# Earlier, per-quarter publication of the expert indices, a split first take on GpSimd, and the key and value clears moved from VectorE to GpSimd

A Trainium2 kernel in raw Bass, reviewed for correctness before it was run.

## The reference

~~~python
import math
import jax, jax.numpy as jnp
from jax import lax
import numpy as np
D_MODEL = 1024
BATCH = 1
SEQ = 1024
DEPTH = 1
CHUNK = 64
D_MIX = D_MODEL
SB_HEADS = 8
SB_HEAD_DIM = 64
D_SB = SB_HEADS * SB_HEAD_DIM
CONV_GROUPS = 8
D_CONV = D_MIX - D_SB
CONV_WIDTH = 3
Q_BLOCK = 128
D_IN_PROJ = 3 * D_SB + 3 * D_CONV
PEER_HEADS = 8
N_KEYS = 128
N_EXPERTS = N_KEYS * N_KEYS
D_KEY = 256
D_HALF = D_KEY // 2
TOPK_HALF = 16
TOPK = 16
TOKEN_BLOCK = 128
EPS = 1e-6
kernel_name = "hymba_stickbreak_shortconv_peer_block"
def _rmsnorm(x, g):
    x32 = x.astype(jnp.float32)
    inv = lax.rsqrt(jnp.mean(x32 * x32, axis=-1, keepdims=True) + EPS)
    return (x32 * inv).astype(x.dtype) * g
def _stick_breaking(q, k, v):
    seq = q.shape[2]
    scale = 1.0 / math.sqrt(q.shape[-1])
    outs = []
    for i in range(seq // Q_BLOCK):
        q0 = i * Q_BLOCK
        kv_len = q0 + Q_BLOCK
        qb = q[:, :, q0:kv_len].astype(jnp.float32)
        kb = k[:, :, :kv_len].astype(jnp.float32)
        vb = v[:, :, :kv_len]
        z = jnp.einsum('bhqd,bhkd->bhqk', qb, kb) * scale
        t_pos = q0 + jnp.arange(Q_BLOCK)
        s_pos = jnp.arange(kv_len)
        mask = s_pos[None, :] < t_pos[:, None]
        log_beta = jax.nn.log_sigmoid(z)
        log_1m = jnp.where(mask, jax.nn.log_sigmoid(-z), 0.0)
        log_stick = lax.cumsum(log_1m, axis=3, reverse=True) - log_1m
        a = jnp.where(mask, jnp.exp(log_beta + log_stick), 0.0)
        outs.append(jnp.einsum('bhqk,bhkd->bhqd', a.astype(vb.dtype), vb))
    return jnp.concatenate(outs, axis=2)
def _short_conv(xc, b_gate, c_gate, conv_w):
    seq = xc.shape[1]
    u = c_gate * xc
    up = jnp.pad(u, ((0, 0), (CONV_WIDTH - 1, 0), (0, 0)))
    y = sum(conv_w[w] * up[:, w:w + seq] for w in range(CONV_WIDTH))
    return b_gate * y
def _peer(h, w_q, sub_keys, expert_u, expert_v):
    bsz, seq, d = h.shape
    tok = h.reshape(bsz * seq, d)
    q = (tok @ w_q).reshape(-1, PEER_HEADS, D_KEY)
    q1, q2 = q[..., :D_HALF], q[..., D_HALF:]
    s1 = jnp.einsum('thd,kd->thk', q1, sub_keys[0]).astype(jnp.float32)
    s2 = jnp.einsum('thd,kd->thk', q2, sub_keys[1]).astype(jnp.float32)
    v1, i1 = lax.top_k(s1, TOPK_HALF)
    v2, i2 = lax.top_k(s2, TOPK_HALF)
    cand_s = (v1[..., :, None] + v2[..., None, :]).reshape(-1, PEER_HEADS, TOPK_HALF * TOPK_HALF)
    cand_i = (i1[..., :, None] * N_KEYS + i2[..., None, :]).reshape(-1, PEER_HEADS, TOPK_HALF * TOPK_HALF)
    top_s, pos = lax.top_k(cand_s, TOPK)
    idx = jnp.take_along_axis(cand_i, pos, axis=-1)
    gate = jax.nn.softmax(top_s, axis=-1).astype(h.dtype)
    n_blk = tok.shape[0] // TOKEN_BLOCK
    xb = tok.reshape(n_blk, TOKEN_BLOCK, d)
    ib = idx.reshape(n_blk, TOKEN_BLOCK, PEER_HEADS, TOPK)
    gb = gate.reshape(n_blk, TOKEN_BLOCK, PEER_HEADS, TOPK)
    def block_fn(args):
        xt, it, gt = args
        u = expert_u[it]
        vv = expert_v[it]
        act = jax.nn.gelu(jnp.einsum('thkd,td->thk', u, xt), approximate=False)
        return jnp.einsum('thk,thkd->td', gt * act, vv)
    out = lax.map(block_fn, (xb, ib, gb))
    return out.reshape(bsz, seq, d)
def setup_inputs(seed: int = 0) -> dict:
    key = jax.random.key(seed)
    ks = jax.random.split(key, 16)
    f32 = jnp.float32
    def gain(k, n):
        return (1.0 + 0.02 * jax.random.normal(k, (DEPTH, n))).astype(f32)
    return {
        "x": jax.random.normal(ks[0], (BATCH, SEQ, D_MODEL), f32),
        "norm1_g": gain(ks[1], D_MODEL),
        "w_in": jax.random.normal(ks[2], (DEPTH, D_MODEL, D_IN_PROJ), f32) * D_MODEL ** -0.5,
        "q_norm_g": gain(ks[3], SB_HEAD_DIM),
        "k_norm_g": gain(ks[4], SB_HEAD_DIM),
        "conv_w": jax.random.normal(ks[5], (DEPTH, CONV_WIDTH, D_CONV), f32) * CONV_WIDTH ** -0.5,
        "sb_out_g": gain(ks[6], D_SB),
        "conv_out_g": gain(ks[7], D_CONV),
        "w_out": jax.random.normal(ks[8], (DEPTH, D_MIX, D_MODEL), f32) * D_MIX ** -0.5,
        "norm2_g": gain(ks[9], D_MODEL),
        "peer_w_q": jax.random.normal(ks[10], (DEPTH, D_MODEL, PEER_HEADS * D_KEY), f32) * D_MODEL ** -0.5,
        "peer_sub_keys": jax.random.normal(ks[11], (DEPTH, 2, N_KEYS, D_HALF), f32) * D_HALF ** -0.5,
        "peer_u": jax.random.normal(ks[12], (DEPTH, N_EXPERTS, D_MODEL), f32) * D_MODEL ** -0.5,
        "peer_v": jax.random.normal(ks[13], (DEPTH, N_EXPERTS, D_MODEL), f32) * 0.5,
    }
def reference(x, norm1_g, w_in, q_norm_g, k_norm_g, conv_w, sb_out_g, conv_out_g,
              w_out, norm2_g, peer_w_q, peer_sub_keys, peer_u, peer_v):
    bsz, seq, _ = x.shape
    for l in range(DEPTH):
        h = _rmsnorm(x, norm1_g[l])
        proj = h @ w_in[l]
        q, k, v, xc, b_gate, c_gate = jnp.split(
            proj, [D_SB, 2 * D_SB, 3 * D_SB, 3 * D_SB + D_CONV, 3 * D_SB + 2 * D_CONV], axis=-1)
        q = _rmsnorm(q.reshape(bsz, seq, SB_HEADS, SB_HEAD_DIM), q_norm_g[l]).transpose(0, 2, 1, 3)
        k = _rmsnorm(k.reshape(bsz, seq, SB_HEADS, SB_HEAD_DIM), k_norm_g[l]).transpose(0, 2, 1, 3)
        v = v.reshape(bsz, seq, SB_HEADS, SB_HEAD_DIM).transpose(0, 2, 1, 3)
        sb = _stick_breaking(q, k, v).transpose(0, 2, 1, 3).reshape(bsz, seq, D_SB)
        cv = _short_conv(xc, b_gate, c_gate, conv_w[l])
        mixed = jnp.concatenate([_rmsnorm(sb, sb_out_g[l]), _rmsnorm(cv, conv_out_g[l])], axis=-1)
        x = x + mixed @ w_out[l]
        h2 = _rmsnorm(x, norm2_g[l])
        x = x + _peer(h2, peer_w_q[l], peer_sub_keys[l], peer_u[l], peer_v[l])
    return x
_drawn_inputs = setup_inputs
def setup_inputs(seed=0):
    import zlib
    import numpy as np
    out = dict(_drawn_inputs(seed))
    spreads = {}
    factors = {'q_norm_g': 11.161,
     'k_norm_g': 15.521,
     'conv_out_g': 2.81,
     'sb_out_g': 5.178,
     'norm2_g': 3.55}
    for name, (base, spread) in spreads.items():
        noise = np.random.default_rng([zlib.crc32(name.encode()), seed]).standard_normal(out[name].shape)
        drawn = base * np.exp(spread * noise) if base else spread * noise
        out[name] = __import__('jax').numpy.asarray(drawn.astype(out[name].dtype))
    for name, factor in factors.items():
        out[name] = (out[name] * factor).astype(out[name].dtype)
    return out
~~~

## The kernel before

This version passed the check below.

Parts that the change does not touch are left out, as marked.

~~~python
from contextlib import ExitStack
import concourse.bass as bass
from concourse import mybir
F32 = mybir.dt.float32
BF16 = mybir.dt.bfloat16
U32 = mybir.dt.uint32
I32 = mybir.dt.int32
ALU = mybir.AluOpType
ACT = mybir.ActivationFunctionType
AX_X = mybir.AxisListType.X
P = 128
D = 1024
S = 1024
BLOCKS = S // P
KD = D // P
HEADS = 8
DH = 64
DSB = HEADS * DH
CH = DSB // P
SCALE = DH ** -0.5
PH = 8
TOPK = 16
NKEYS = 128
PICKS = PH * TOPK
GROUP = 4
GROUPS = PICKS // GROUP
U_SLOTS = 8
V_SLOTS = 16
W_SLOTS = 4
PIECES = 48
PIECE_Q, PIECE_K, PIECE_V, PIECE_XC, PIECE_C, PIECE_B, PIECE_OUT, PIECE_PEER = 0, 4, 8, 12, 16, 20, 24, 32
EPS = 1e-6
MASKED = -1e30
TAKEN = -3e38
MAGIC = float(0x5F3759DF)
S_NORM1 = 0
S_PROJ = 2
S_QK = 4
S_CONV = 5
S_HEAD = 6
S_CONV_OUT = 14
S_SB = 15
S_OUT = 16
S_NORM2 = 17
S_PEER = 18
S_RANK = 20
S_JOIN = {22: 0, 24: 1, 25: 2, 26: 3}
S_LOOK = {24: 0, 26: 1, 27: 2, 28: 3}
S_LAST = 28
PIECES_AT = {**{S_PROJ + i: (4 * i, 4 * i + 4) for i in range(3)},
             **{S_CONV + i: (12 + 2 * i, 14 + 2 * i) for i in range(6)},
             **{S_CONV_OUT + i: (24 + 2 * i, 26 + 2 * i) for i in range(2)}, S_OUT: (28, 32),
             **{S_PEER + i: (32 + 4 * i, 36 + 4 * i) for i in range(4)}}
C_G1, C_CONV, C_GCV, C_GSB, C_GQ, C_GK, C_END = 0, 8, 20, 24, 28, 29, 30
def build(nc, x, wstream, chan, keys, norm2_g, peer_u, peer_v, out):
    with ExitStack() as ctx:
        def sb(name, shape, dt=F32):
            return ctx.enter_context(nc.sbuf_tensor(name, shape, dt))
        def ps(name, shape):
            return ctx.enter_context(nc.psum_tensor(name, shape, F32))
        def sem(name):
            return ctx.enter_context(nc.semaphore(name))
        u_ring = sb("u_ring", [P, U_SLOTS, D])
        v_ring = sb("v_ring", [P, V_SLOTS, D])
        w_ring = sb("w_ring", [P, W_SLOTS, 1024])
        kT = sb("kT", [P, CH, S])
        vals_sb = sb("vals_sb", [P, BLOCKS, DSB])
        x_next = sb("x_next", [P, D])
        x_mix = sb("x_mix", [P, D])
# ... lines 70 to 82 left out
        diag = sb("diag", [P, 2, GROUP, P])
        keysT = sb("keysT", [P, 2 * NKEYS])
        ident = sb("ident", [P, P])
        ones = sb("ones", [P, 1])
        chan_sb = sb("chan_sb", [P, C_END])
        iota_i = sb("iota_i", [P, TOPK], I32)
        iota_f = sb("iota_f", [P, TOPK])
        top_v = sb("top_v", [P, 2 * PH, TOPK])
        top_i = sb("top_i", [P, 2 * PH, TOPK], U32)
        sum_v = sb("sum_v", [P, PH, TOPK])
        sum_p = sb("sum_p", [P, PH, TOPK], U32)
        top_f = rd[:, 0:256].rearrange("p (c k) -> p c k", c=2 * PH)
        pos = rd[:, 256:512].bitcast(U32).rearrange("p (i k) -> p i k", i=2)
        pos_f = rd[:, 512:768].rearrange("p (i k) -> p i k", i=2)
        sel = rd[:, 768:1024].rearrange("p (i k) -> p i k", i=2)
        gate_e = sb("gate_e", [P, PH, TOPK])
        gate_next = sb("gate_next", [P, PH, TOPK])
        gate_mix = sb("gate_mix", [P, PICKS])
        den = sb("den", [P, PH])
        rden = sb("rden", [P, PH])
        idx_next = sb("idx_next", [P, PICKS], U32)
        idx_mix = sb("idx_mix", [P, PICKS], U32)
        idx_now = sb("idx_now", [P, 2, V_SLOTS], U32)
        ss = sb("ss", [P, 2 * HEADS])
        rs_a = sb("rs_a", [P, 2 * HEADS])
        rs_t = sb("rs_t", [P, 2 * HEADS])
        inv1 = sb("inv1", [P, 1])
        invqk = sb("invqk", [P, 2 * HEADS])
        ss2 = sb("ss2", [P, 2])
        inv2 = sb("inv2", [P, 2])
        invh = sb("invh", [P, 1])
        dots = sb("dots", [P, 2, GROUP])
        acts = sb("acts", [P, 2, GROUP])
        wgt = sb("wgt", [P, 2, GROUP])
        acc = ps("acc", [P, D])
        pz = ps("pz", [P, S])
        pt = ps("pt", [P, 1024])
        pm = ps("pm", [P, 1024])
        po = pm[:, 512:1024]
        consts_in = sem("consts_in")
        consts_set = sem("consts_set")
        iota_set = sem("iota_set")
        x_in = sem("x_in")
        residual_in = sem("residual_in")
        w_in = [sem(f"w_in{i}") for i in range(W_SLOTS)]
        piece_done = sem("piece_done")
        norm1 = sem("norm1")
        h_ready = sem("h_ready")
        h_turned = sem("h_turned")
        hT_ready = sem("hT_ready")
        qk_sq = sem("qk_sq")
        qk_norm = sem("qk_norm")
        v_kept = sem("v_kept")
        qk_turned = sem("qk_turned")
        qkT_ready = sem("qkT_ready")
        xc_kept = sem("xc_kept")
        u_ready = sem("u_ready")
        cv_raw = sem("cv_raw")
        cv_sq = sem("cv_sq")
        cvT_ready = sem("cvT_ready")
# ... lines 143 to 145 left out
        z_masked = sem("z_masked")
        beta_ready = sem("beta_ready")
        a_ready = sem("a_ready")
        a_turned = sem("a_turned")
        aT_ready = sem("aT_ready")
        av_done = sem("av_done")
        sb_kept = sem("sb_kept")
        sb_turned = sem("sb_turned")
        sbT_ready = sem("sbT_ready")
        h2_ready = sem("h2_ready")
        h2_turned = sem("h2_turned")
        h2T_ready = sem("h2T_ready")
        pq_ready = sem("pq_ready")
        s_psum = sem("s_psum")
        s_ready = sem("s_ready")
        s_ranked = sem("s_ranked")
        gate_arg = sem("gate_arg")
        gate_exp = sem("gate_exp")
        picks_ready = sem("picks_ready")
        idx_taken = sem("idx_taken")
        idx_slice = sem("idx_slice")
        h_mix_set = sem("h_mix_set")
        x_mix_set = sem("x_mix_set")
        u_in = [sem(f"u_in{i}") for i in range(U_SLOTS)]
        v_in = [sem(f"v_in{i}") for i in range(V_SLOTS)]
        dots_done = sem("dots_done")
        gelu_done = sem("gelu_done")
        wgt_ready = sem("wgt_ready")
        diag_ready = sem("diag_ready")
        group_done = sem("group_done")
        acc_free = sem("acc_free")
        x_mix_free = sem("x_mix_free")
        y_out = sem("y_out")
        passed = sem("passed")
        own_v = sem("own_v")
        def wait(eng, s, value):
            if not (isinstance(value, int) and value <= 0):
                eng.wait_ge(s, value)
        def apart(eng):
            eng.sem_inc(passed, 1)
        def keys_of(b):
            return P if isinstance(b, int) else S
        def grid(ap, n):
            return ap.rearrange("p (a b) -> p a b", a=n)
        def spread(ap, n):
            return ap.unsqueeze(2).to_broadcast([ap.shape[0], ap.shape[1], n])
        block = ctx.enter_context(nc.Block())
        @block.sync
        def _(sp):
# ... lines 195 to 197 left out
            def weights(b, pieces):
                for j in pieces:
                    if j == PIECE_OUT - W_SLOTS:
                        wait(sp, x_mix_set, b)
                        sp.dma_start(x_next[:], x[bass.ds(b * P, P), :]).then_inc(residual_in, 16)
                    wait(sp, piece_done, b * PIECES + j - W_SLOTS + 1)
                    sp.dma_start(w_ring[:, j % W_SLOTS, :], wstream[j]).then_inc(w_in[j % W_SLOTS], 16)
            def first(b):
                wait(sp, s_ranked, 4 * b)
                sp.dma_start(rb[:], x[bass.ds(b * P, P), :]).then_inc(x_in, 16)
                weights(b, range(W_SLOTS))
# ... lines 209 to 221 left out
                first(b + 1)
                store(b - 1)
            rest(BLOCKS - 1)
            store(BLOCKS - 2)
            store(BLOCKS - 1)
            sp.wait_ge(y_out, 16 * BLOCKS)
        @block.gpsimd
        def _(pool):
            nc.gpsimd.memset(ident[:], 0.0).then_inc(consts_set, 1)
            nc.gpsimd.memset(band[:], 0.0).then_inc(consts_set, 1)
            nc.gpsimd.iota(iota_i[:], [[1, TOPK]], base=0, channel_multiplier=0).then_inc(iota_set, 1)
            nc.gpsimd.memset(ones[:], 1.0).then_inc(consts_set, 1)
            pool.wait_ge(consts_set, 3)
            nc.gpsimd.affine_select(out=ident[:], in_=ident[:], compare_op=ALU.not_equal, fill=1.0, base=0,
                                    pattern=[[-1, P]], channel_multiplier=1).then_inc(consts_set, 1)
            nc.gpsimd.affine_select(out=band[:], in_=band[:], compare_op=ALU.is_gt, fill=MASKED,
                                    base=(BLOCKS - 1) * P, pattern=[[-1, S + 7 * P]],
                                    channel_multiplier=1).then_inc(consts_set, 1)
            def take(b):
                pool.wait_ge(picks_ready, b + 1)
                apart(pool)
                nc.gpsimd.tensor_copy(idx_mix[:], idx_next[:]).then_inc(idx_taken, 1)
                pool.wait_ge(idx_taken, b + 1)
                apart(pool)
            def two_rounds(b, m):
                for r in range(2):
                    first = m * 2 * V_SLOTS + r * V_SLOTS
                    nc.gpsimd.tensor_copy(idx_now[:, r, :], idx_mix[:, bass.ds(first, V_SLOTS)]).then_inc(idx_slice, 1)
                    pool.wait_ge(idx_slice, (b * (PICKS // V_SLOTS)) + 2 * m + r + 1)
                    apart(pool)
                    for g in range(V_SLOTS // GROUP):
                        n = b * GROUPS + (2 * m + r) * (V_SLOTS // GROUP) + g
                        wait(pool, dots_done, n + 1 - U_SLOTS // GROUP)
                        apart(pool)
                        for j in range(g * GROUP, (g + 1) * GROUP):
                            nc.gpsimd.indirect_dma_start(
                                out=u_ring[:, j % U_SLOTS, :], out_offset=None, in_=peer_u,
                                in_offset=bass.IndirectOffsetOnAxis(ap=idx_now[:, r, j:j + 1], axis=0),
                            ).then_inc(u_in[j % U_SLOTS], 16)
                        wait(pool, group_done, n + 1 - V_SLOTS // GROUP)
                        apart(pool)
                        for j in range(g * GROUP, (g + 1) * GROUP):
                            nc.gpsimd.indirect_dma_start(
                                out=v_ring[:, j, :], out_offset=None, in_=peer_v,
                                in_offset=bass.IndirectOffsetOnAxis(ap=idx_now[:, r, j:j + 1], axis=0),
                            ).then_inc(v_in[j], 16)
            rounds = PICKS // (2 * V_SLOTS)
            take(0)
            two_rounds(0, 0)
            with pool.Fori(1, rounds) as m:
                two_rounds(0, m)
            with pool.Fori(1, BLOCKS) as b:
                take(b)
                with pool.Fori(0, rounds) as m:
                    two_rounds(b, m)
        @block.tensor
        def _(pe):
            def piece(b, j):
                pe.wait_ge(w_in[j % W_SLOTS], 16 * (b * (PIECES // W_SLOTS) + j // W_SLOTS + 1))
                return w_ring[:, j % W_SLOTS, :]
            def product(b, j):
                w = piece(b, j)
                if j < PIECE_XC:
                    o = (pm[:, 0:512], pm[:, 512:1024], pz[:, 0:512])[j // 4]
                    terms = [(o, hT[:, k, :], w[:, (k % 2) * 512:(k % 2 + 1) * 512], k == 0, k == KD - 1)
                             for k in (2 * (j % 4), 2 * (j % 4) + 1)]
                elif PIECE_OUT <= j < PIECE_PEER:
                    o, src = ((pz, cvT), (pm, sbT))[(j - PIECE_OUT) // 4]
                    half = (j % 4) // 2
                    terms = [(o[:, half * 512:(half + 1) * 512], src[:, c, :],
                              w[:, (c % 2) * 512:(c % 2 + 1) * 512], c == 0, c == CH - 1)
                             for c in (2 * (j % 2), 2 * (j % 2) + 1)]
                else:
                    q = (j - PIECE_PEER) // 4
                    bank = 0 if j < PIECE_OUT else (q % 2) * 512
                    o = pm[:, bank + (j % 4) * P:bank + (j % 4 + 1) * P]
                    terms = [(o, w[:, k * P:(k + 1) * P], hT[:, k, :], k == 0, k == KD - 1) for k in range(KD)]
# ... lines 299 to 305 left out
            def scores(b, i):
                if i == 0:
                    pe.wait_ge(v_kept, b + 1)
                    pe.wait_ge(qkT_ready, 2 * b + 2)
                wait(pe, z_masked, b * HEADS + i)
                r = DH * (i % 2)
                for o in range(0, keys_of(b), 512):
                    mm = nc.tensor.matmul(pz[:, o:min(o + 512, keys_of(b))], qT[r:r + DH, i // 2, :],
                                          kT[r:r + DH, i // 2, o:min(o + 512, keys_of(b))],
                                          start=True, stop=True)
                mm.then_inc(z_psum, 1)
            def values(b, h):
                pe.wait_ge(aT_ready, b * HEADS + h + 1)
                tiles = keys_of(b) // P
                for t in range(tiles):
                    mm = nc.tensor.matmul(po[:, h * DH:(h + 1) * DH], rd[:, t * P:(t + 1) * P],
                                          vals_sb[:, t, h * DH:(h + 1) * DH],
                                          start=(t == 0), stop=(t == tiles - 1))
                mm.then_inc(av_done, 1)
# ... lines 325 to 344 left out
            def late(b, t):
                if t == S_NORM1 + 1:
                    pe.wait_ge(h_ready, b + 1)
                    wait(pe, h2T_ready, b)
                    turn(pt, ra, KD).then_inc(h_turned, 1)
                if S_HEAD < t <= S_HEAD + HEADS:
# ... lines 351 to 362 left out
                if t == S_NORM2:
                    pe.wait_ge(h2_ready, b + 1)
                    turn(pt, h_next, KD).then_inc(h2_turned, 1)
                if t == S_PROJ:
                    pe.wait_ge(hT_ready, b + 1)
                    wait(pe, s_ready, b * 4)
                if t == S_CONV + 2:
                    pe.wait_ge(xc_kept, b + 1)
# ... lines 371 to 386 left out
            def mix(b, n):
# ... lines 388 to 390 left out
                for j in range(GROUP):
                    k = n * GROUP + j
                    pe.wait_ge(v_in[k % V_SLOTS], 16 * (b * (PICKS // V_SLOTS) + k // V_SLOTS + 1))
                    for half in range(2):
                        mm = nc.tensor.matmul(acc[:, half * 512:(half + 1) * 512], diag[:, n % 2, j, :],
                                              v_ring[:, k % V_SLOTS, half * 512:(half + 1) * 512],
                                              start=(k == 0), stop=(k == PICKS - 1))
                mm.then_inc(group_done, 1)
            pe.wait_ge(consts_in, 48)
# ... lines 400 to 407 left out
                        mix(b - 1, t - 1)
                    late(b, t)
                mix(b - 1, GROUPS - 1)
            for n in range(GROUPS):
                mix(BLOCKS - 1, n)
        @block.scalar
        def _(act):
            copy = ACT.Copy
            def front(b, t):
                if t == S_NORM1 + 1:
                    act.wait_ge(norm1, b + 1)
                    nc.scalar.activation(ra[:, 0:D], rb[:], copy, scale=inv1[:]).then_inc(h_ready, 1)
                if t == S_QK:
                    act.wait_ge(piece_done, b * PIECES + PIECE_K + 4)
                    for i in range(2):
                        nc.scalar.activation(rc[:, i * 512:(i + 1) * 512], pm[:, i * 512:(i + 1) * 512],
                                             ACT.Square).then_inc(qk_sq, 1)
                if t == S_QK + 1:
                    act.wait_ge(qk_turned, b + 1)
                    nc.scalar.activation(qT[:], grid(pt[:, 0:512], CH), copy,
                                         scale=chan_sb[:, C_GQ:C_GQ + 1]).then_inc(qkT_ready, 1)
                    nc.scalar.activation(kT[:, :, bass.ds(b * P, P)], grid(pt[:, 512:1024], CH), copy,
                                         scale=chan_sb[:, C_GK:C_GK + 1]).then_inc(qkT_ready, 1)
                    act.wait_ge(piece_done, b * PIECES + PIECE_V + 4)
                    nc.scalar.activation(vals_sb[:, bass.ds(b, 1), :], pz[:, 0:512].unsqueeze(1),
                                         copy).then_inc(v_kept, 1)
                if t == S_CONV + 2:
                    act.wait_ge(piece_done, b * PIECES + PIECE_XC + 4)
                    nc.scalar.activation(h_next[:, 0:512], pm[:, 0:512], copy).then_inc(xc_kept, 1)
                if t == S_CONV + 6:
                    act.wait_ge(cv_raw, b + 1)
                    nc.scalar.activation(h_next[:, 512:1024], h_next[:, 0:512], ACT.Square).then_inc(cv_sq, 1)
                if S_HEAD < t <= S_HEAD + HEADS:
                    h = t - S_HEAD - 1
                    act.wait_ge(a_turned, b * HEADS + h + 1)
                    wait(act, av_done, b * HEADS + h)
                    if h == 0:
                        wait(act, s_psum, 4 * b)
                    n = keys_of(b)
                    nc.scalar.activation(rd[:, 0:n], pt[:, 0:n], copy).then_inc(aT_ready, 1)
                if S_HEAD <= t < S_HEAD + HEADS:
                    i = t - S_HEAD
                    act.wait_ge(z_masked, b * HEADS + i + 1)
                    n = keys_of(b)
                    nc.scalar.activation(rb[:, 0:n], ra[:, 0:n], ACT.Sigmoid, scale=SCALE)
                    nc.scalar.activation(rc[:, 0:n], ra[:, 0:n], ACT.Sigmoid, scale=-SCALE).then_inc(beta_ready, 1)
                if t == S_SB:
                    act.wait_ge(av_done, (b + 1) * HEADS)
                    nc.scalar.activation(rd[:, 0:512], po, copy).then_inc(sb_kept, 1)
                if t == S_NORM2 + 1:
                    act.wait_ge(h2_turned, b + 1)
                    nc.scalar.activation(hT[:], grid(pt[:], KD), copy).then_inc(h2T_ready, 1)
                if S_RANK <= t < S_RANK + 4:
                    q, o = t - S_RANK, ((t - S_RANK) % 2) * 512
                    act.wait_ge(s_psum, 4 * b + q + 1)
                    if q >= 2:
                        act.wait_ge(s_ranked, 4 * b + q - 1)
                    nc.scalar.activation(rb[:, o:o + 512], pz[:, o:o + 512], copy).then_inc(s_ready, 1)
                if S_PEER + 1 <= t < S_PEER + 5:
                    q, o = t - S_PEER - 1, ((t - S_PEER - 1) % 2) * 512
                    act.wait_ge(piece_done, b * PIECES + PIECE_PEER + 4 * (q + 1))
                    if q == 0:
                        act.wait_ge(sb_turned, b + 1)
                    nc.scalar.activation(rd[:, o:o + 512], pm[:, o:o + 512], copy).then_inc(pq_ready, 1)
                if t == S_LAST - 1:
                    act.wait_ge(gate_arg, b + 1)
                    nc.scalar.activation(gate_e[:], gate_e[:], ACT.Exp).then_inc(gate_exp, 1)
            def diagonals(b, n):
                act.wait_ge(wgt_ready, b * GROUPS + n + 1)
                if n == 0:
                    act.wait_ge(acc_free, b + 1)
                else:
                    wait(act, group_done, b * GROUPS + n - 1)
                for j in range(GROUP):
                    a = nc.scalar.activation(diag[:, n % 2, j, :], ident[:], copy, scale=wgt[:, n % 2, j:j + 1])
                a.then_inc(diag_ready, 1)
            def gelu(b, n):
                act.wait_ge(dots_done, b * GROUPS + n + 1)
                nc.scalar.activation(acts[:, n % 2, :], dots[:, n % 2, :], ACT.Gelu).then_inc(gelu_done, 1)
            def take_h(b):
                act.wait_ge(picks_ready, b + 1)
                nc.scalar.activation(h_mix[:], h_next[:], copy).then_inc(h_mix_set, 1)
            def take_gates(b):
                nc.scalar.activation(gate_mix[:], gate_next[:].rearrange("p h k -> p (h k)"),
                                     copy).then_inc(h_mix_set, 1)
            def take_residual(b):
                act.wait_ge(x_mix_free, b + 1)
                nc.scalar.activation(x_mix[:], x_next[:], copy).then_inc(x_mix_set, 1)
            act.wait_ge(consts_in, 48)
            act.wait_ge(consts_set, 5)
            for t in range(S_LAST + 1):
                front(0, t)
            take_h(0)
            take_gates(0)
            with act.Fori(1, BLOCKS) as b:
                for t in range(GROUPS):
                    if t >= 1:
                        diagonals(b - 1, t - 1)
                    front(b, t)
                    gelu(b - 1, t)
                    if t == 1:
                        take_residual(b - 1)
# ... lines 510 to 520 left out
        def _(dve):
            V = nc.vector
# ... lines 523 to 528 left out
            def inverse_root(b, o, sums, n, scale, done=None):
                a, t = rs_a[:, 0:n], rs_t[:, 0:n]
                step(V.tensor_scalar(a, sums, scale, EPS, ALU.mult, ALU.add))
                settle(b)
                step(V.tensor_scalar(o.bitcast(I32), a.bitcast(I32), 1, None, ALU.logical_shift_right))
                settle(b)
                step(V.tensor_scalar(o.bitcast(I32), o.bitcast(I32), -1.0, MAGIC, ALU.mult, ALU.add))
                settle(b)
                for i in range(4):
                    step(V.tensor_tensor(t, o, o, ALU.mult))
                    settle(b)
                    step(V.scalar_tensor_tensor(t, t, -0.5, a, ALU.mult, ALU.mult))
                    settle(b)
                    last = V.scalar_tensor_tensor(o, t, 1.5, o, ALU.add, ALU.mult)
# ... lines 543 to 549 left out
            def mask(b, i):
# ... lines 551 to 555 left out
                V.tensor_tensor(ra[:, 0:n], pz[:, 0:n], band[:, bass.ds((BLOCKS - 1 - b) * P, n)],
                                ALU.add).then_inc(z_masked, 1)
            def stick(b, i):
                n = keys_of(b)
# ... lines 560 to 562 left out
                settle(b)
                V.tensor_tensor(rb[:, 0:n - 1], rb[:, 0:n - 1], ra[:, 1:n], ALU.mult).then_inc(a_ready, 1)
            def rank(b, q):
                dve.wait_ge(s_ready, 4 * b + q + 1)
# ... lines 567 to 586 left out
            def combine(b, q, ranked):
                dve.wait_ge(s_ranked, 4 * b + ranked)
                first = top_v[:, 4 * q:4 * q + 4:2, :].unsqueeze(3).to_broadcast([P, 2, TOPK, TOPK])
                second = top_v[:, 4 * q + 1:4 * q + 4:2, :].unsqueeze(2).to_broadcast([P, 2, TOPK, TOPK])
                step(V.tensor_tensor(rc[:, 0:512].rearrange("p (h i j) -> p h i j", h=2, i=TOPK), first, second,
                                     ALU.add))
                settle(b)
                apart(dve)
# ... lines 595 to 613 left out
            def look_up(b, q):
                k0, n = 2 * q * TOPK, 2 * TOPK
                flat = sum_p[:, 2 * q:2 * q + 2, :].rearrange("p h k -> p (h k)")
                step(V.tensor_scalar(pos[:, 0, k0:k0 + n], flat, 4, None, ALU.logical_shift_right))
                step(V.tensor_scalar(pos[:, 1, k0:k0 + n], flat, 15, None, ALU.bitwise_and))
                step(V.tensor_copy(top_f[:, 4 * q:4 * q + 4, :], top_i[:, 4 * q:4 * q + 4, :]))
                settle(b)
                step(V.tensor_copy(pos_f[:, :, k0:k0 + n], pos[:, :, k0:k0 + n]))
                settle(b)
                hot = [ra[:, i * 512:(i + 1) * 512] for i in range(2)]
                for i in range(2):
                    step(V.tensor_tensor(grid(hot[i], n), iota_f[:].unsqueeze(1).to_broadcast([P, n, TOPK]),
                                         spread(pos_f[:, i, k0:k0 + n], TOPK), ALU.is_equal))
                settle(b)
                for i in range(2):
                    h = hot[i].rearrange("p (h k a) -> p h k a", h=2, a=TOPK)
                    step(V.tensor_tensor(h, h, top_f[:, 4 * q + i:4 * q + 4:2, :].unsqueeze(2)
                                         .to_broadcast([P, 2, TOPK, TOPK]), ALU.mult))
                settle(b)
                for i in range(2):
                    step(V.tensor_reduce(sel[:, i, k0:k0 + n], grid(hot[i], n), AX_X, ALU.add))
                settle(b)
            def early(b, t):
                if t == S_NORM1:
                    dve.wait_ge(x_in, 16 * (b + 1))
                    square_sum(b, rb[:], ra[:, 0:D], ss[:, 0:1])
                    settle(b)
                    inverse_root(b, inv1[:], ss[:, 0:1], 1, 1.0 / D, done=norm1)
                if t == S_PROJ:
                    dve.wait_ge(h_turned, b + 1)
                    V.tensor_tensor(hT[:], grid(pt[:], KD), spread(chan_sb[:, C_G1:C_G1 + KD], P),
                                    ALU.mult).then_inc(hT_ready, 1)
                if S_HEAD <= t < S_HEAD + HEADS:
                    mask(b, t - S_HEAD)
                if t == S_CONV + 4:
                    step(V.tensor_copy(uT[:, :, 0:2], uT[:, :, P:P + 2]))
                    settle(b)
                    dve.wait_ge(xc_kept, b + 1)
                    dve.wait_ge(piece_done, b * PIECES + PIECE_C + 4)
                    V.tensor_tensor(uT[:, :, 2:P + 2], grid(pm[:, 0:512], CH), grid(h_next[:, 0:512], CH),
                                    ALU.mult).then_inc(u_ready, 1)
                if t == S_CONV + 6:
                    dve.wait_ge(piece_done, b * PIECES + PIECE_B + 4)
                    V.tensor_tensor(grid(h_next[:, 0:512], CH), grid(pm[:, 0:512], CH),
                                    grid(h_next[:, 512:1024], CH), ALU.mult).then_inc(cv_raw, 1)
                    dve.wait_ge(cv_raw, b + 1)
                    V.tensor_tensor(cvT[:], grid(h_next[:, 0:512], CH), spread(chan_sb[:, C_GCV:C_GCV + CH], P),
                                    ALU.mult).then_inc(cvT_ready, 1)
                if t == S_CONV + 7:
                    dve.wait_ge(cv_ss, b + 1)
                    V.tensor_copy(ss2[:, 1:2], pm[:, 0:1]).then_inc(cv_ss_kept, 1)
                if t == S_OUT:
                    dve.wait_ge(sb_turned, b + 1)
                    V.tensor_tensor(sbT[:], grid(pt[:, 0:512], CH), spread(chan_sb[:, C_GSB:C_GSB + CH], P),
                                    ALU.mult).then_inc(sbT_ready, 1)
                if t == S_NORM2:
                    dve.wait_ge(residual_in, 16 * (b + 1))
                    for i, o in ((1, pz), (0, pm)):
                        dve.wait_ge(piece_done, b * PIECES + PIECE_OUT + 8 - 4 * i)
                        step(V.scalar_tensor_tensor(x_next[:], o[:], inv2[:, i:i + 1], x_next[:], ALU.mult, ALU.add))
                        settle(b)
                    square_sum(b, x_next[:], ra[:, 0:D], ss[:, 0:1])
                    settle(b)
                    inverse_root(b, invh[:], ss[:, 0:1], 1, 1.0 / D)
                    V.scalar_tensor_tensor(h_next[:], x_next[:], invh[:], g2_all[:], ALU.mult,
                                           ALU.mult).then_inc(h2_ready, 1)
                if t in S_JOIN:
                    combine(b, S_JOIN[t], min(4, t - S_RANK))
                    if S_JOIN[t] == 3:
                        V.tensor_tensor(gate_e[:], sum_v[:], sum_v[:, :, 0:1].to_broadcast([P, PH, TOPK]),
                                        ALU.subtract).then_inc(gate_arg, 1)
            def late(b, t):
                if t == S_QK:
                    dve.wait_ge(qk_sq, 2 * (b + 1))
                    step(V.tensor_reduce(ss[:], grid(rc[:], 2 * HEADS), AX_X, ALU.add))
                    settle(b)
                    inverse_root(b, invqk[:], ss[:], 2 * HEADS, 1.0 / DH)
                    for i in range(2):
                        V.tensor_tensor(grid(rb[:, i * 512:(i + 1) * 512], HEADS),
                                        grid(pm[:, i * 512:(i + 1) * 512], HEADS),
                                        spread(invqk[:, i * HEADS:(i + 1) * HEADS], DH),
                                        ALU.mult).then_inc(qk_norm, 1)
                if S_HEAD <= t < S_HEAD + HEADS:
                    stick(b, t - S_HEAD)
                if t == S_CONV + 4:
# ... lines 699 to 701 left out
                    for c in range(CH):
                        step(V.tensor_scalar(y[:, c, :], uT[:, c, 0:P], tap(0, c), None, ALU.mult))
                    for w in (1, 2):
                        settle(b)
                        for c in range(CH):
                            step(V.scalar_tensor_tensor(y[:, c, :], uT[:, c, w:w + P], tap(w, c), y[:, c, :],
                                                        ALU.mult, ALU.add))
                    settle(b)
                if t == S_SB:
                    dve.wait_ge(sb_kept, b + 1)
                    square_sum(b, rd[:, 0:512], rb[:, 0:512], ss2[:, 0:1])
                    settle(b)
                    inverse_root(b, inv2[:], ss2[:], 2, 1.0 / DSB)
                if S_RANK <= t < S_RANK + 4:
                    rank(b, t - S_RANK)
                if t in S_LOOK:
                    look_up(b, S_LOOK[t])
                if t == S_LAST:
                    dve.wait_ge(gate_exp, b + 1)
                    step(V.tensor_reduce(den[:], gate_e[:], AX_X, ALU.add))
                    settle(b)
                    step(V.reciprocal(rden[:], den[:]))
                    settle(b)
                    wait(dve, h_mix_set, 2 * b)
                    step(V.tensor_tensor(gate_next[:], gate_e[:], spread(rden[:], TOPK), ALU.mult))
                    wait(dve, idx_taken, b)
                    V.scalar_tensor_tensor(idx_next[:], sel[:, 0, :], float(NKEYS), sel[:, 1, :], ALU.mult,
                                           ALU.add).then_inc(picks_ready, 1)
            def weights(b, n):
                dve.wait_ge(gelu_done, b * GROUPS + n + 1)
                if n == 0:
                    dve.wait_ge(h_mix_set, 2 * b + 2)
                V.tensor_tensor(wgt[:, n % 2, :], acts[:, n % 2, :], gate_mix[:, n * GROUP:(n + 1) * GROUP],
                                ALU.mult).then_inc(wgt_ready, 1)
            def dot(b, n):
                for j in range(GROUP):
                    k = n * GROUP + j
                    dve.wait_ge(u_in[k % U_SLOTS], 16 * (b * (PICKS // U_SLOTS) + k // U_SLOTS + 1))
                    u = u_ring[:, k % U_SLOTS, :]
                    d = V.tensor_tensor_reduce(u, u, h_mix[:], 1.0, 0.0, ALU.mult, ALU.add,
                                               dots[:, n % 2, j:j + 1])
                d.then_inc(dots_done, 1)
            def finish(b):
                dve.wait_ge(group_done, (b + 1) * GROUPS)
                dve.wait_ge(x_mix_set, b + 1)
                V.tensor_tensor(x_mix[:], acc[:], x_mix[:], ALU.add).then_inc(acc_free, 1)
            dve.sem_inc(acc_free, 1)
            step(V.memset(uT[:], 0.0))
            step(V.memset(kT[:], 0.0))
            step(V.memset(vals_sb[:], 0.0))
            dve.wait_ge(iota_set, 1)
            step(V.tensor_copy(iota_f[:], iota_i[:]))
            settle(0)
            set_up = count["here"]
            dve.wait_ge(consts_in, 48)
            dve.wait_ge(consts_set, 5)
            for t in range(S_LAST + 1):
                early(0, t)
                late(0, t)
            count["front"] = count["here"] - set_up
            dve.wait_ge(h_mix_set, 1)
            dot(0, 0)
            with dve.Fori(1, BLOCKS) as b:
                count["here"] = set_up
                for t in range(GROUPS):
                    if t >= 1:
                        weights(b - 1, t - 1)
                    early(b, t)
# ... lines 770 to 781 left out
def kernel(x, norm1_g, w_in, q_norm_g, k_norm_g, conv_w, sb_out_g, conv_out_g, w_out, norm2_g, peer_w_q,
# ... lines 783 to 814 left out
    ins = [nc.dram_tensor(k, v.shape, F32, kind="ExternalInput").ap() for k, v in arrays.items()]
    out = nc.dram_tensor("y_out_dram", (S, D), F32, kind="ExternalOutput").ap()
# ... lines 817 to 820 left out
~~~

## The change

The change shortens the serial start of the kernel. Each `look_up` now writes its own 32 columns of `idx_next` and signals `idx_ready`. For the first block, GpSimd can therefore begin the gathers of two rounds after one quarter, taking the other three quarters afterwards. The single `picks_ready` signal becomes `idx_ready` and `gates_ready`, and the copy into `h_mix` waits only for the transpose of `h_next`. The zeroing of `kT` and `vals_sb` moves to GpSimd behind a new semaphore, `keys_cleared`.

~~~diff
--- before.py
+++ after.py
@@ -44,9 +44,9 @@
 S_NORM2 = 17
 S_PEER = 18
 S_RANK = 20
 S_JOIN = {22: 0, 24: 1, 25: 2, 26: 3}
-S_LOOK = {24: 0, 26: 1, 27: 2, 28: 3}
+S_LOOK = {23: 0, 25: 1, 27: 2, 28: 3}
 S_LAST = 28
 PIECES_AT = {**{S_PROJ + i: (4 * i, 4 * i + 4) for i in range(3)},
              **{S_CONV + i: (12 + 2 * i, 14 + 2 * i) for i in range(6)},
              **{S_CONV_OUT + i: (24 + 2 * i, 26 + 2 * i) for i in range(2)}, S_OUT: (28, 32),
@@ -120,8 +120,9 @@
         pm = ps("pm", [P, 1024])
         po = pm[:, 512:1024]
         consts_in = sem("consts_in")
         consts_set = sem("consts_set")
+        keys_cleared = sem("keys_cleared")
         iota_set = sem("iota_set")
         x_in = sem("x_in")
         residual_in = sem("residual_in")
         w_in = [sem(f"w_in{i}") for i in range(W_SLOTS)]
@@ -160,9 +161,10 @@
         s_ready = sem("s_ready")
         s_ranked = sem("s_ranked")
         gate_arg = sem("gate_arg")
         gate_exp = sem("gate_exp")
-        picks_ready = sem("picks_ready")
+        idx_ready = sem("idx_ready")
+        gates_ready = sem("gates_ready")
         idx_taken = sem("idx_taken")
         idx_slice = sem("idx_slice")
         h_mix_set = sem("h_mix_set")
         x_mix_set = sem("x_mix_set")
@@ -236,13 +238,15 @@
                                     pattern=[[-1, P]], channel_multiplier=1).then_inc(consts_set, 1)
             nc.gpsimd.affine_select(out=band[:], in_=band[:], compare_op=ALU.is_gt, fill=MASKED,
                                     base=(BLOCKS - 1) * P, pattern=[[-1, S + 7 * P]],
                                     channel_multiplier=1).then_inc(consts_set, 1)
-            def take(b):
-                pool.wait_ge(picks_ready, b + 1)
+            nc.gpsimd.memset(kT[:], 0.0).then_inc(keys_cleared, 1)
+            nc.gpsimd.memset(vals_sb[:], 0.0).then_inc(keys_cleared, 1)
+            def take(b, begin=0, end=PICKS):
+                pool.wait_ge(idx_ready, 4 * b + end * 4 // PICKS)
                 apart(pool)
-                nc.gpsimd.tensor_copy(idx_mix[:], idx_next[:]).then_inc(idx_taken, 1)
-                pool.wait_ge(idx_taken, b + 1)
+                nc.gpsimd.tensor_copy(idx_mix[:, begin:end], idx_next[:, begin:end]).then_inc(idx_taken, 1)
+                pool.wait_ge(idx_taken, b + 1 if begin == 0 and end < PICKS else b + 2)
                 apart(pool)
             def two_rounds(b, m):
                 for r in range(2):
                     first = m * 2 * V_SLOTS + r * V_SLOTS
@@ -265,10 +269,11 @@
                                 out=v_ring[:, j, :], out_offset=None, in_=peer_v,
                                 in_offset=bass.IndirectOffsetOnAxis(ap=idx_now[:, r, j:j + 1], axis=0),
                             ).then_inc(v_in[j], 16)
             rounds = PICKS // (2 * V_SLOTS)
-            take(0)
+            take(0, 0, 2 * V_SLOTS)
             two_rounds(0, 0)
+            take(0, 2 * V_SLOTS, PICKS)
             with pool.Fori(1, rounds) as m:
                 two_rounds(0, m)
             with pool.Fori(1, BLOCKS) as b:
                 take(b)
@@ -422,8 +427,10 @@
                     for i in range(2):
                         nc.scalar.activation(rc[:, i * 512:(i + 1) * 512], pm[:, i * 512:(i + 1) * 512],
                                              ACT.Square).then_inc(qk_sq, 1)
                 if t == S_QK + 1:
+                    if isinstance(b, int):
+                        act.wait_ge(keys_cleared, 2)
                     act.wait_ge(qk_turned, b + 1)
                     nc.scalar.activation(qT[:], grid(pt[:, 0:512], CH), copy,
                                          scale=chan_sb[:, C_GQ:C_GQ + 1]).then_inc(qkT_ready, 1)
                     nc.scalar.activation(kT[:, :, bass.ds(b * P, P)], grid(pt[:, 512:1024], CH), copy,
@@ -484,11 +491,12 @@
             def gelu(b, n):
                 act.wait_ge(dots_done, b * GROUPS + n + 1)
                 nc.scalar.activation(acts[:, n % 2, :], dots[:, n % 2, :], ACT.Gelu).then_inc(gelu_done, 1)
             def take_h(b):
-                act.wait_ge(picks_ready, b + 1)
+                act.wait_ge(h2_turned, b + 1)
                 nc.scalar.activation(h_mix[:], h_next[:], copy).then_inc(h_mix_set, 1)
             def take_gates(b):
+                act.wait_ge(gates_ready, b + 1)
                 nc.scalar.activation(gate_mix[:], gate_next[:].rearrange("p h k -> p (h k)"),
                                      copy).then_inc(h_mix_set, 1)
             def take_residual(b):
                 act.wait_ge(x_mix_free, b + 1)
@@ -632,8 +640,12 @@
                 settle(b)
                 for i in range(2):
                     step(V.tensor_reduce(sel[:, i, k0:k0 + n], grid(hot[i], n), AX_X, ALU.add))
                 settle(b)
+                if not isinstance(b, int):
+                    dve.wait_ge(idx_taken, b + 1)
+                V.scalar_tensor_tensor(idx_next[:, k0:k0 + n], sel[:, 0, k0:k0 + n], float(NKEYS),
+                                       sel[:, 1, k0:k0 + n], ALU.mult, ALU.add).then_inc(idx_ready, 1)
             def early(b, t):
                 if t == S_NORM1:
                     dve.wait_ge(x_in, 16 * (b + 1))
                     square_sum(b, rb[:], ra[:, 0:D], ss[:, 0:1])
@@ -722,12 +734,10 @@
                     settle(b)
                     step(V.reciprocal(rden[:], den[:]))
                     settle(b)
                     wait(dve, h_mix_set, 2 * b)
-                    step(V.tensor_tensor(gate_next[:], gate_e[:], spread(rden[:], TOPK), ALU.mult))
-                    wait(dve, idx_taken, b)
-                    V.scalar_tensor_tensor(idx_next[:], sel[:, 0, :], float(NKEYS), sel[:, 1, :], ALU.mult,
-                                           ALU.add).then_inc(picks_ready, 1)
+                    V.tensor_tensor(gate_next[:], gate_e[:], spread(rden[:], TOPK),
+                                    ALU.mult).then_inc(gates_ready, 1)
             def weights(b, n):
                 dve.wait_ge(gelu_done, b * GROUPS + n + 1)
                 if n == 0:
                     dve.wait_ge(h_mix_set, 2 * b + 2)
@@ -746,10 +756,8 @@
                 dve.wait_ge(x_mix_set, b + 1)
                 V.tensor_tensor(x_mix[:], acc[:], x_mix[:], ALU.add).then_inc(acc_free, 1)
             dve.sem_inc(acc_free, 1)
             step(V.memset(uT[:], 0.0))
-            step(V.memset(kT[:], 0.0))
-            step(V.memset(vals_sb[:], 0.0))
             dve.wait_ge(iota_set, 1)
             step(V.tensor_copy(iota_f[:], iota_i[:]))
             settle(0)
             set_up = count["here"]
~~~

## The check

The check is the build for the chip, then a run in the instruction-level simulator with its race detector on. The run must end, and the outputs must be finite and agree with the reference within bounds. The ways it can end:

A. it passes
B. a data race: two accesses to the same memory (SBUF, PSUM or DRAM) that nothing orders, a PSUM bank conflict among them
C. a semaphore race: a wait that different increments can meet, or an increment or clear that is not ordered with a wait and can change what the wait sees
D. deadlock or hang: instructions wait on each other for ever, whether the build finds the cycle, the simulator stops, or the run times out
E. NaN or inf turns up in an output or on the way
F. wrong values: finite, but they differ from the reference by more than the check allows
G. a read of memory that was never written or still holds another tile's data, or an access out of bounds
H. the build refuses the kernel: no space, an operand or instruction that the hardware rules do not allow, or a check of the builder such as low-precision accumulation
I. the chip stops the program with an error

## The review, before the run

**`rd` at step 23 (least trust).** The tiles `top_f`, `pos`, `pos_f` and `sel` all live in `rd`, and the first `look_up` moves from step 24 to 23. ScalarE fills `rd` with peer queries at steps 19 to 22, and TensorE reads them for the scores.

- In `late(23)`, `rank(b, 3)` comes before `look_up(b, 0)` and begins with `dve.wait_ge(s_ready, 4 * b + q + 1)`, which is 4b+4.
- ScalarE gives that count only after `act.wait_ge(s_psum, 4 * b + q + 1)`, so TensorE's last read of `rd` is finished. Safe.

**Inputs of the earlier look-ups.**
- `sum_p` for quarter 0 comes from `combine` at step 22. The ranking at 22 and 23 stands between; its body is not shown, but its dependent passes need `settle`, which covers every earlier step.
- `top_i[:, 0:4]` is covered by `combine`'s wait `s_ranked >= 4b+2`.
- Quarter 1 at step 25 follows `combine(1)` at 24. Quarters 2 and 3 keep steps 27 and 28.
- `ra` is scratch and is written only after two settles.

**`idx_next`.**
- Quarter q writes columns 32q to 32q+31, after a `settle` on the `sel` reductions.
- `take(0, 0, 32)` waits for 32*4//128 = 1 and reads exactly columns 0 to 31. `take(0, 32, 128)` waits for 4. Later takes wait for 4b+4.
- DVE may still be writing columns 32 and up during the first take; the byte ranges are disjoint.

**`idx_taken`.**
- Block 0 raises it to 1 and then 2, with waits 1 and 2. Block b raises it to b+2 and waits for b+2.
- `dve.wait_ge(idx_taken, b + 1)` therefore means `take(b-1)` is complete; for b=1 it needs 2, which is both halves. Block 0 has nothing to overwrite.

**`idx_mix`.** `two_rounds(0, 0)` reads columns 0:16 and 16:32 only, so nothing unwritten is read. The second take writes 32:128, and the Pool waits for its own completion before reading. The Trainium skill's GPSIMD engine reference says consecutive Pool instructions are no barrier between cores, and these waits respect that.

**Deadlock.**
- In block 0 DVE never waits for the Pool during the front, so stalling in `two_rounds(0, 0)` on `dots_done` is harmless.
- In trip b=1, DVE reaches the `idx_taken >= 2` wait at step 23. Earlier dots already needed groups beyond 7, so the second take has run.
- For b≥2 the take precedes every gather of that block.

**`h_mix` and gates.**
- `take_h` now waits for `h2_turned`. TensorE counts that after `h2_ready`, so the `h_next` written by DVE is visible.
- The old readers of `h_mix` are the dots of block b-1. `gelu(b-1, 31)` has waited for `dots_done >= 32b`, and it comes earlier on ScalarE.
- `take_gates` waits for `gates_ready`, the last front instruction on DVE. That restores the ordering `picks_ready` gave ScalarE for its next write of `rd`.
- DVE still waits for `h_mix_set >= 2b` before rewriting `gate_next`.

**`kT` and `vals_sb`.**
- Two Pool memsets give `keys_cleared` = 2. ScalarE waits for 2 before its first write to either.
- TensorE's full-width reads in block 1 follow through `qkT_ready` and `v_kept`. All columns are zeroed.

**Step counts.** The Trainium skill's VectorE page warns that a same-engine read after write needs a semaphore, so the `own_v` arithmetic matters. Two set-up steps and one front step are gone. `count` derives both, and the traced front and loop bodies lose the same step. The new index write is not a step in either.

**Resources and numerics.** There are two more semaphores on balance, and no new memory. The index formula is the same, sliced. Operands and dtypes are otherwise unchanged.

Omitted lines could still name `picks_ready`, but each visible producer and consumer was replaced.

Chances: A 88%, B 4%, C 2%, D 2%, E 0.5%, F 1.5%, G 1%, H 1%, I 0%.

Forecast: A

## The result

The version passed the check.

## Why

The version passed, and the kernel before it passed too. No run with one part taken out is shown, so each order below is read from code. The counterfactuals are not run.

**`rd` reuse at step 23.** `top_f`, `pos`, `pos_f` and `sel` share `rd` with the peer queries.
- At t = 23 `late` calls `rank(b, 3)` before `look_up(b, 0)`. `rank` opens with `dve.wait_ge(s_ready, 4 * b + q + 1)`, which is 4b+4.
- ScalarE gives that fourth count only behind `act.wait_ge(s_psum, 4 * b + q + 1)`, so the queries of all four quarters have been used.
- At step 22 the wait would be only 4b+3. Quarter 3's queries occupy `rd[:, 512:1024]`, exactly where `pos_f` and `sel` lie. A move one step earlier would probably have raced.

**The split index take.**
- `pool.wait_ge(idx_ready, 4 * b + end * 4 // PICKS)` gives 1 for columns 0:32 and 4 for 32:128. Quarter q writes columns 32q to 32q+31, so the first take reads only finished columns while VectorE fills others.
- `two_rounds(0, 0)` needs only `idx_mix` columns 0 to 31.
- Block 0 increments `idx_taken` twice and later blocks once, so the total after block b is b+2. The conditional wait `b + 1 if begin == 0 and end < PICKS else b + 2` follows that.
- Had the second take waited for 1, the first take's increment would have met it. `idx_now` could then have been copied too early.

**Overwriting `idx_next`.** In trip b, `dve.wait_ge(idx_taken, b + 1)` means that `take(b - 1)` is complete. With the value b, the first of block 0's two takes, which covers one quarter of the columns, would already have met the wait in trip 1; the other columns would have been left to the chain in the next paragraph.

**No cycle on that wait.** In code order at t = 23 of trip 1, `weights(0, 22)` precedes the look-up. It needs `gelu_done` 23, hence `dots_done` 23, hence group 22's gathers. Those belong to `two_rounds(0, 2)`, after the second take. The wait for `idx_taken` 2 is then already met.

**Clears on GpSimd.** Both memsets increment `keys_cleared`, and `act.wait_ge(keys_cleared, 2)` stands before ScalarE's first write to `kT` and `vals_sb`. Without it a late memset could erase block 0's keys. TensorE's full-width reads in later trips follow through `qkT_ready` and `v_kept`. Only the front needs the wait, since the clear happens once.

**`h_mix` and the gates.** `h2_turned` follows `h2_ready`, and nothing shown writes `h_next` between step 17 and `take_h`. The gate copy has its own `gates_ready`.

**`sel` against ScalarE's next `rd` write.** `gates_ready` is not on the instruction that reads `sel`. It is on a later VectorE instruction, and by that path the order rests on that engine's in-order execution.

**Step counts.** The steps removed come from functions traced by both the front and the loop, or from set-up, and `count` is measured from the code.

The evidence does not settle how much time is saved. The placement of `take_h` and `dot` inside the trip, TensorE's increments of `s_psum`, the bodies of `settle` and `rank`, and the set-up of `count` are in lines left out.

## On a chip

The simulator pass does not show the time gained, nor how the moved memsets and earlier gathers share the SBUF port pair with VectorE on a chip. The Trainium skill's GPSIMD engine reference says that one Pool instruction does not wait for other cores' writes of the previous one; the code puts `idx_taken` and `idx_slice` waits after the copies, so that hazard looks covered, but no chip run is shown.

## The review in hindsight

The forecast was right. The deciding step was the one it trusted least: it noticed that `rank(b, 3)` comes before `look_up(b, 0)` in the same step. From there it followed `s_ready` 4b+4 back to `s_psum`, which shows `rd` free. Its count of `idx_taken` as b+2 after each block was another necessary check.

Two points were thinner than they read. "Earlier dots already needed groups beyond 7" was stated without a line; `weights(0, 22)` waiting on `gelu_done` supplies it. "That restores the ordering `picks_ready` gave ScalarE" skips a difference: `picks_ready` sat on the instruction that read `sel`, while `gates_ready` sits on a later one and relies on VectorE's order.

The claim that `gelu(b-1, 31)` precedes `take_h` on ScalarE in the loop depends on lines left out, and could have been marked so.

## What to carry to other kernels

When one signal is split into several, recount every wait on it, including the trip that increments a different number of times, and check that no earlier increment can meet a later wait. When work moves to an earlier step, list every buffer it overlays and find the wait in that step that proves the previous tenant's last reader is done. When a clear moves to another engine, give it a completion count, wait for the full count before the first real write, and check that every reader of bytes left cleared is ordered behind it too.
